# Rescheduling the attention loop: weight low-half splits move from GpSimd to VectorE, MLA shared-key copies get their own step, and one gate unit moves ahead of MLA unit 0

A Trainium2 kernel in raw Bass, reviewed for correctness before it was run.

## The reference

~~~python
import numpy as np
import jax
import jax.numpy as jnp
from jax import lax
D_MODEL = 1024
BATCH = 1
SEQ = 512
DEPTH = 2
EPS = 1e-6
ROPE_THETA = 10000.0
NEG = -1e30
TINY = 1e-30
Q_BLOCK = 128
NSA_HEADS = 8
NSA_KV_GROUPS = 2
NSA_HEAD_DIM = 64
CMP_BLOCK = 32
CMP_STRIDE = 16
CMP_HIDDEN = 4 * NSA_HEAD_DIM
SLC_BLOCK = 64
SLC_TOPK = 16
N_LOCAL_FORCED = 2
FORCE_BONUS = 1e4
SLC_Q_BLOCK = 64
WINDOW = 512
MLA_HEADS = 8
MLA_Q_LORA = 256
MLA_KV_LORA = 128
MLA_NOPE = 64
MLA_ROPE = 32
MLA_V = 64
D_FF = 4 * D_MODEL
NSA_Q_COLS = NSA_HEADS * NSA_HEAD_DIM
NSA_KV_COLS = 2 * NSA_KV_GROUPS * NSA_HEAD_DIM
NSA_GATE_COLS = 3 * NSA_HEADS
IN_SPLITS = (NSA_Q_COLS, NSA_KV_COLS, NSA_KV_COLS, NSA_KV_COLS, NSA_GATE_COLS,
             MLA_Q_LORA, MLA_KV_LORA, MLA_ROPE, D_MODEL, D_MODEL)
IN_COLS = sum(IN_SPLITS)
kernel_name = 'hybrid_nsa_mla_gated_block'
def rms_norm(x, g):
    xf = x.astype(jnp.float32)
    y = xf * lax.rsqrt(jnp.mean(xf * xf, axis=-1, keepdims=True) + EPS)
    return (y * g.astype(jnp.float32)).astype(x.dtype)
def rope(x, pos):
    d = x.shape[-1]
    inv = ROPE_THETA ** (-jnp.arange(0, d, 2, dtype=jnp.float32) / d)
    ang = pos.astype(jnp.float32)[:, None] * inv[None, :]
    cos, sin = jnp.cos(ang), jnp.sin(ang)
    x1, x2 = jnp.split(x.astype(jnp.float32), 2, axis=-1)
    out = jnp.concatenate([x1 * cos - x2 * sin, x1 * sin + x2 * cos], axis=-1)
    return out.astype(x.dtype)
def masked_softmax(s, mask):
    sf = jnp.where(mask, s.astype(jnp.float32), NEG)
    m = jnp.max(sf, axis=-1, keepdims=True)
    e = jnp.where(mask, jnp.exp(sf - m), 0.0)
    p = e / jnp.maximum(jnp.sum(e, axis=-1, keepdims=True), TINY)
    return p.astype(s.dtype)
def split_cols(t):
    offsets = np.cumsum(np.array(IN_SPLITS))[:-1].tolist()
    return jnp.split(t, offsets, axis=-1)
def overlap_matrix(n_cmp, n_slc):
    start = np.arange(n_cmp) * CMP_STRIDE
    sel = np.arange(n_slc) * SLC_BLOCK
    lo = np.maximum(start[:, None], sel[None, :])
    hi = np.minimum(start[:, None] + CMP_BLOCK, sel[None, :] + SLC_BLOCK)
    return (np.clip(hi - lo, 0, None) / CMP_BLOCK).astype(np.float32)
_gather_bg = jax.vmap(jax.vmap(lambda t, i: t[i]))
def nsa_attention(q_flat, kv_cmp, kv_slc, kv_win, gate_logits, cmp_pe, cmp_w1, cmp_w2, pos):
    B, S, _ = q_flat.shape
    G, R, hd = NSA_KV_GROUPS, NSA_HEADS // NSA_KV_GROUPS, NSA_HEAD_DIM
    scale = hd ** -0.5
    q = rope(q_flat.reshape(B, S, G, R, hd).transpose(0, 2, 3, 1, 4), pos)
    def split_kv(kv):
        a = kv.reshape(B, S, 2, G, hd).transpose(2, 0, 3, 1, 4)
        return rope(a[0], pos), a[1]
    k_c, v_c = split_kv(kv_cmp)
    k_s, v_s = split_kv(kv_slc)
    k_w, v_w = split_kv(kv_win)
    n_cmp = (S - CMP_BLOCK) // CMP_STRIDE + 1
    blk_idx = jnp.arange(n_cmp)[:, None] * CMP_STRIDE + jnp.arange(CMP_BLOCK)[None, :]
    def compress(t, j):
        tb = t[:, :, blk_idx] + cmp_pe[j]
        h = jax.nn.silu(tb.reshape(B, G, n_cmp, CMP_BLOCK * hd) @ cmp_w1[j])
        return h @ cmp_w2[j]
    kc = compress(k_c, 0)
    vc = compress(v_c, 1)
    cmp_end = jnp.arange(n_cmp) * CMP_STRIDE + CMP_BLOCK - 1
    cmp_mask = cmp_end[None, :] <= pos[:, None]
    s_cmp = jnp.einsum('bgrsd,bgnd->bgrsn', q, kc) * scale
    p_cmp = masked_softmax(s_cmp, cmp_mask)
    o_cmp = jnp.einsum('bgrsn,bgnd->bgrsd', p_cmp, vc)
    n_slc = S // SLC_BLOCK
    k_top = min(SLC_TOPK, n_slc)
    ov = jnp.asarray(overlap_matrix(n_cmp, n_slc))
    imp = jnp.einsum('bgrsn,nj->bgsj', p_cmp.astype(jnp.float32), ov)
    blk = jnp.arange(n_slc)[None, :]
    cur = (pos // SLC_BLOCK)[:, None]
    causal = blk <= cur
    forced = (blk == 0) | ((cur - blk >= 0) & (cur - blk < N_LOCAL_FORCED))
    score = jnp.where(causal, imp + jnp.where(forced, FORCE_BONUS, 0.0), NEG)
    vals, sel_idx = lax.top_k(score, k_top)
    sel_ok = vals > 0.5 * NEG
    QS = SLC_Q_BLOCK
    nq = S // QS
    qc = jnp.moveaxis(q.reshape(B, G, R, nq, QS, hd), 3, 0)
    ic = jnp.moveaxis(sel_idx.reshape(B, G, nq, QS, k_top), 2, 0)
    okc = jnp.moveaxis(sel_ok.reshape(B, G, nq, QS, k_top), 2, 0)
    pc = pos.reshape(nq, QS)
    def slc_block(args):
        qb, ib, okb, tb = args
        tok = (ib[..., None] * SLC_BLOCK + jnp.arange(SLC_BLOCK)).reshape(
            ib.shape[:-1] + (ib.shape[-1] * SLC_BLOCK,))
        kg = _gather_bg(k_s, tok)
        vg = _gather_bg(v_s, tok)
        mask = jnp.repeat(okb, SLC_BLOCK, axis=-1) & (tok <= tb[:, None])
        s = jnp.einsum('bgrqd,bgqtd->bgrqt', qb, kg) * scale
        p = masked_softmax(s, mask[:, :, None])
        return jnp.einsum('bgrqt,bgqtd->bgrqd', p, vg)
    o_slc = lax.map(slc_block, (qc, ic, okc, pc))
    o_slc = jnp.moveaxis(o_slc, 0, 3).reshape(B, G, R, S, hd)
    nb = S // Q_BLOCK
    pad = ((0, 0), (0, 0), (WINDOW, 0), (0, 0))
    band = jnp.arange(nb)[:, None] * Q_BLOCK + jnp.arange(Q_BLOCK + WINDOW)[None, :]
    kband = jnp.moveaxis(jnp.pad(k_w, pad)[:, :, band], 2, 0)
    vband = jnp.moveaxis(jnp.pad(v_w, pad)[:, :, band], 2, 0)
    kpos = band - WINDOW
    qw = jnp.moveaxis(q.reshape(B, G, R, nb, Q_BLOCK, hd), 3, 0)
    pw = pos.reshape(nb, Q_BLOCK)
    def win_block(args):
        qb, kb, vb, tq, tk = args
        diff = tq[:, None] - tk[None, :]
        mask = (tk[None, :] >= 0) & (diff >= 0) & (diff < WINDOW)
        s = jnp.einsum('bgrqd,bgkd->bgrqk', qb, kb) * scale
        p = masked_softmax(s, mask)
        return jnp.einsum('bgrqk,bgkd->bgrqd', p, vb)
    o_win = lax.map(win_block, (qw, kband, vband, pw, kpos))
    o_win = jnp.moveaxis(o_win, 0, 3).reshape(B, G, R, S, hd)
    g = jax.nn.sigmoid(gate_logits).reshape(B, S, 3, G, R).transpose(2, 0, 3, 4, 1)[..., None]
    o = g[0] * o_cmp + g[1] * o_slc + g[2] * o_win
    return o.transpose(0, 3, 1, 2, 4).reshape(B, S, NSA_HEADS * hd)
def mla_attention(cq, ckv, k_rope_raw, q_norm, kv_norm, w_uq, w_ukv, pos):
    B, S, _ = cq.shape
    H = MLA_HEADS
    dq = MLA_NOPE + MLA_ROPE
    q = (rms_norm(cq, q_norm) @ w_uq).reshape(B, S, H, dq).transpose(0, 2, 1, 3)
    q = jnp.concatenate([q[..., :MLA_NOPE], rope(q[..., MLA_NOPE:], pos)], axis=-1)
    kv = (rms_norm(ckv, kv_norm) @ w_ukv).reshape(B, S, H, MLA_NOPE + MLA_V).transpose(0, 2, 1, 3)
    k_nope, v = kv[..., :MLA_NOPE], kv[..., MLA_NOPE:]
    k_pe = rope(k_rope_raw[:, None], pos)
    k = jnp.concatenate([k_nope, jnp.broadcast_to(k_pe, (B, H, S, MLA_ROPE))], axis=-1)
    scale = dq ** -0.5
    nb = S // Q_BLOCK
    qc = jnp.moveaxis(q.reshape(B, H, nb, Q_BLOCK, dq), 2, 0)
    pc = pos.reshape(nb, Q_BLOCK)
    def blk(args):
        qb, tq = args
        s = jnp.einsum('bhqd,bhkd->bhqk', qb, k) * scale
        p = masked_softmax(s, tq[:, None] >= pos[None, :])
        return jnp.einsum('bhqk,bhkd->bhqd', p, v)
    o = jnp.moveaxis(lax.map(blk, (qc, pc)), 0, 2).reshape(B, H, S, MLA_V)
    return o.transpose(0, 2, 1, 3).reshape(B, S, H * MLA_V)
def setup_inputs(seed: int = 0) -> dict:
    key = jax.random.key(seed)
    ks = jax.random.split(key, 20)
    L = DEPTH
    hd = NSA_HEAD_DIM
    def nrm(k, shape, scale):
        return jax.random.normal(k, shape, jnp.float32) * scale
    def gain(k, shape):
        return 1.0 + nrm(k, shape, 0.02)
    return {
        'x': nrm(ks[0], (BATCH, SEQ, D_MODEL), 1.0),
        'attn_norm': gain(ks[1], (L, D_MODEL)),
        'w_in': nrm(ks[2], (L, D_MODEL, IN_COLS), D_MODEL ** -0.5),
        'cmp_pe': nrm(ks[3], (L, 2, CMP_BLOCK, hd), 0.1),
        'cmp_w1': nrm(ks[4], (L, 2, CMP_BLOCK * hd, CMP_HIDDEN), (CMP_BLOCK * hd) ** -0.5),
        'cmp_w2': nrm(ks[5], (L, 2, CMP_HIDDEN, hd), CMP_HIDDEN ** -0.5),
        'nsa_w_o': nrm(ks[6], (L, NSA_Q_COLS, D_MODEL), NSA_Q_COLS ** -0.5),
        'mla_q_norm': gain(ks[7], (L, MLA_Q_LORA)),
        'mla_kv_norm': gain(ks[8], (L, MLA_KV_LORA)),
        'mla_w_uq': nrm(ks[9], (L, MLA_Q_LORA, MLA_HEADS * (MLA_NOPE + MLA_ROPE)), MLA_Q_LORA ** -0.5),
        'mla_w_ukv': nrm(ks[10], (L, MLA_KV_LORA, MLA_HEADS * (MLA_NOPE + MLA_V)), MLA_KV_LORA ** -0.5),
        'mla_w_o': nrm(ks[11], (L, MLA_HEADS * MLA_V, D_MODEL), (MLA_HEADS * MLA_V) ** -0.5),
        'w_out': nrm(ks[12], (L, D_MODEL, D_MODEL), D_MODEL ** -0.5),
        'mlp_norm': gain(ks[13], (L, D_MODEL)),
        'w_up': nrm(ks[14], (L, D_MODEL, D_FF), D_MODEL ** -0.5),
        'w_down': nrm(ks[15], (L, D_FF, D_MODEL), D_FF ** -0.5),
        'final_norm': gain(ks[16], (D_MODEL,)),
    }
def reference(x, attn_norm, w_in, cmp_pe, cmp_w1, cmp_w2, nsa_w_o, mla_q_norm, mla_kv_norm,
              mla_w_uq, mla_w_ukv, mla_w_o, w_out, mlp_norm, w_up, w_down, final_norm):
    S = x.shape[1]
    pos = jnp.arange(S, dtype=jnp.int32)
    for l in range(DEPTH):
        xn = rms_norm(x, attn_norm[l])
        (nsa_q, kv_c, kv_s, kv_w, nsa_g, cq, ckv, k_rope_raw,
         gate_a, gate_b) = split_cols(xn @ w_in[l])
        o_a = nsa_attention(nsa_q, kv_c, kv_s, kv_w, nsa_g, cmp_pe[l], cmp_w1[l], cmp_w2[l], pos)
        o_b = mla_attention(cq, ckv, k_rope_raw, mla_q_norm[l], mla_kv_norm[l],
                            mla_w_uq[l], mla_w_ukv[l], pos)
        merged = (jax.nn.sigmoid(gate_a) * (o_a @ nsa_w_o[l])
                  + jax.nn.sigmoid(gate_b) * (o_b @ mla_w_o[l]))
        x = x + merged @ w_out[l]
        hn = rms_norm(x, mlp_norm[l])
        x = x + jnp.square(jax.nn.relu(hn @ w_up[l])) @ w_down[l]
    return rms_norm(x, final_norm)
_drawn_inputs = setup_inputs
def setup_inputs(seed=0):
    import zlib
    import numpy as np
    out = dict(_drawn_inputs(seed))
    spreads = {}
    factors = {'attn_norm': 8.0,
     'cmp_pe': 2.711,
     'mla_q_norm': 8.0,
     'mla_kv_norm': 8.0,
     'final_norm': 2.846}
    for name, (base, spread) in spreads.items():
        noise = np.random.default_rng([zlib.crc32(name.encode()), seed]).standard_normal(out[name].shape)
        drawn = base * np.exp(spread * noise) if base else spread * noise
        out[name] = jnp.asarray(drawn.astype(out[name].dtype))
    for name, factor in factors.items():
        out[name] = (out[name] * factor).astype(out[name].dtype)
    return out
~~~

## The kernel before

This version passed the check below.

Parts that the change does not touch are left out, as marked.

~~~python
from contextlib import ExitStack
import concourse.bass as bass
from concourse import mybir
F32 = mybir.dt.float32
R32 = mybir.dt.float32r
BF16 = mybir.dt.bfloat16
ACT = mybir.ActivationFunctionType
ALU = mybir.AluOpType
AX = mybir.AxisListType
P = 128
L = 2
S = 512
D = 1024
KT = D // P
QT = S // P
HD = 64
HEADS = 8
PAIRS = HEADS // 2
N_CMP = (S - 32) // 16 + 1
NC = 32
EPS = 1e-6
TINY = 1e-30
NSA_SCALE = HD ** -0.5
MLA_SCALE = 96 ** -0.5
NGATE = 2 * KT
PREFIX = [("KC", 0), ("VC", 0), ("KS", 0), ("V", 0), ("KW", 0), ("V", 1), ("Q", 0), ("CQ", 0), ("Q", 1), ("CQ", 1),
          ("W1", 0), ("CQ", 2), ("W1", 1), ("Q", 2), ("W1", 2), ("MISC", 0), ("W1", 3), ("Q", 3), ("W1", 4), ("GATE", 0),
          ("GATE", 1), ("W1", 5), ("W2K", 0), ("GATE", 2), ("W1", 6), ("GATE", 3), ("W1", 7), ("GATE", 4), ("W2V", 0)]
FIRST_GATE, EARLY = 5, 12
DURING = [("GATE", i) for i in range(FIRST_GATE, EARLY)] + [("MLA", 0)] + [("GATE", i) for i in range(EARLY, NGATE)]
LATE = [("MLA", 1), ("MLA", 2), ("WA", 0), ("MLA", 3), ("WA", 1), ("WA", 2), ("WA", 3)]
UNITS = PREFIX + DURING + LATE
UNIT = {item: u for u, item in enumerate(UNITS)}
U_WB = len(UNITS)
U_OUT = U_WB + KT // 2
U_MLP = U_OUT + KT
QUARTERS = 4
U_QUARTER = 2 * KT
NU = U_MLP + QUARTERS * U_QUARTER
SMALL_UNITS = ("W1", "W2K", "W2V")
SMALL = [u for u, item in enumerate(UNITS) if item[0] in SMALL_UNITS]
BIG = [u for u in range(NU) if u not in SMALL]
SN = {u: n for n, u in enumerate(SMALL)}
BN = {u: b for b, u in enumerate(BIG)}
NS, NB = len(SMALL), len(BIG)
BN.update({NU + b: NB + b for b in range(2)})
SMALL_AT = {("CQ", 0): [0], ("CQ", 1): [1], ("CQ", 2): [2], ("Q", 2): [3], ("MISC", 0): [4], ("Q", 3): [5],
# ... lines 48 to 53 left out
NSA_JOBS = [(t, e, br, qt) for t in range(PAIRS) for e in range(2) for br in range(2) for qt in reversed(range(QT))]
MLA_JOBS = [(t, e, 0, qt) for t in range(PAIRS) for e in range(2) for qt in reversed(range(QT))]
JOBS = NSA_JOBS + MLA_JOBS
NJ, NSA_NJ = len(JOBS), len(NSA_JOBS)
NHP = NJ // QT
NHEAD = 2 * HEADS
PT_STEP = 384
PT_LEN = 3 * PT_STEP + S
LAG_SUM, LAG_T, LAG_SPLIT, LAG_PV, LAG_O = 2, 4, 5, 7, 8
STEPS = NJ + LAG_O + 2
LATE_AT = {STEPS - 5: [0, 2], STEPS - 4: [1, 3], STEPS - 3: [4, 5]}
LATE_ROW = {m: j + 1 for m, j in ((2, NJ - 5), (3, NJ - 4), (4, NJ - 3), (5, NJ - 1))}
PROB_ROWS = [0, 1, 2, 3, 6]
PIECES = 4
FIRST_STEPS = [0, 0, 1, 1, 2, 3, 4, 5, 6, 7, 8, 9]
FILL = {i: [] for i in range(STEPS)}
FILL[10].append((("WT", 0), 0))
FILL[12].append((("WT", 1), 0))
for n in range(len(DURING) * PIECES):
    at = FIRST_STEPS[n] if n < 3 * PIECES else 11 + (n - 3 * PIECES) * 4 // 3
    FILL[at].append((DURING[n // PIECES], n % PIECES))
for item, steps in ((("MLA", 1), (65, 66, 67, 71)), (("MLA", 2), (73, 74, 75, 78)), (("WA", 0), (76, 77, 79, 80)),
                    (("MLA", 3), (81, 82, 83, 86)), (("WA", 1), (84, 85, 87, 88)), (("WA", 2), (90, 91, 93, 94)),
                    (("WA", 3), (96, 97, 98, 99))):
    for piece, i in enumerate(steps):
        FILL[i].append((item, piece))
FIRST_STEP = {item: min(i for i in FILL if (item, 0) in FILL[i]) for item in DURING + LATE}
LAST_STEP = {item: max(i for i in FILL if any(item == x for x, _ in FILL[i])) for item in DURING + LATE}
SPLIT_STEP = {}
for u in range(UNIT[DURING[0]] + 1, U_WB + 2):
    SPLIT_STEP[u] = max(FIRST_STEP[UNITS[u - 1]] if u <= U_WB else 0,
                        max([LAST_STEP.get(UNITS[v], -1) + 1 for v in BIG if v < min(u, U_WB) and (u - v) % 2 == 0], default=0))
def tile_of(item, piece):
    name, i = item
    if name == "MLA":
        return [("MQ", i, 0), ("MQ", i, 1), ("MK", i, 0), ("MV", i, 0)][piece]
    if name == "WA":
        return ("A", 2 * i + piece // 2)
    return item
def ends(item, piece):
    return not (item[0] == "GATE" and piece < PIECES - 1 or item[0] == "WA" and piece % 2 == 0)
FIRST_TILES = [("KC", 0), ("VC", 0), ("KS", 0), ("KW", 0), ("Q", 0), ("CQ", 0), ("Q", 1), ("CQ", 1), ("CQ", 2), ("Q", 2),
               ("CM", 0), ("MISC", 0), ("CB", 0), ("CB", 1), ("GT", 0), ("Q", 3), ("HT", 0), ("GATE", 0), ("GATE", 1),
               ("W2K", 0), ("GATE", 2), ("CS", 0), ("GATE", 3), ("CS", 1), ("GATE", 4), ("HT", 1), ("W2V", 0)]
ENDED = [(i, tile_of(*piece)) for i in range(STEPS) for piece in FILL[i] if ends(*piece)]
TILES = FIRST_TILES + [t for _, t in ENDED]
TILE = {t: g for g, t in enumerate(TILES)}
G_OUT = len(TILES)
G_MLP = G_OUT + KT
NG = G_MLP + QUARTERS * U_QUARTER
GFREE0 = KT + 4
EMPTY = {}
for i, t in ENDED:
    EMPTY[t] = max([i + 1] + list(EMPTY.values()))
EMPTY_AT = {i: [t for t in EMPTY if EMPTY[t] == i] for i in range(-2, STEPS + 1)}
BANK = {t: g % 4 for g, t in enumerate(FIRST_TILES)}
# ... lines 110 to 112 left out
for n, t in enumerate(shared):
    BANK[t] = (n + 1 + BANK["GATE", FIRST_GATE - 1]) % 2
LAST_BANKS = [0, 1, 4, 5]
BANKS = [BANK[t] for t in TILES] + [LAST_BANKS[n % 4] for n in range(NG - G_OUT)]
BEFORE = [max([h for h in range(g) if BANKS[h] == BANKS[g]],
              default=max([-len(LAST_BANKS)] + [h - NG for h in range(NG) if BANKS[h] == BANKS[g]])) for g in range(NG)]
LAST_T = [max(g for g, t in enumerate(FIRST_TILES) if BANK[t] == 2 + i) for i in range(2)]
ROPED = [("KC", 0), ("KS", 0), ("KW", 0), ("Q", 0), ("Q", 1), ("Q", 2), ("Q", 3)]
PR_ATTN, PR_MLP, PR_QN, PR_KVN, PR_PE, NPAR = 0, 8, 16, 18, 19, 51
QK_AFTER = [NSA_NJ // 2, NSA_NJ, NSA_NJ + 8, NSA_NJ + 16]
V_AFTER = [8, NSA_NJ // QT, NSA_NJ // QT + 2, NSA_NJ // QT + 4]
MHI, MLO = {}, {}
for i in range(STEPS):
    for t in EMPTY_AT[i] + EMPTY_AT[i - 1]:
        if (t[0] in ("MK", "MV")) == (t in EMPTY_AT[i]) and t[0] in ("MQ", "MK", "MV"):
            MHI[t] = len(MHI)
    for name, p in DURING + LATE:
        if name == "MLA" and p < 2:
            if FIRST_STEP[name, p] == i:
                MHI["PE", p] = len(MHI)
            if FIRST_STEP[name, p] == i - 1:
                MLO["PE", p] = len(MLO)
    for t in EMPTY_AT[i - 2]:
        if t[0] == "MQ":
            MLO[t] = len(MLO)
NMHI, NMLO = len(MHI), len(MLO)
AREA = 10240
class Chain:
    def __init__(self, eng, sem):
        self.eng, self.sem, self.n = eng, sem, 0
    def restart(self):
        self.eng.sem_clear(self.sem)
        self.n = 0
    def mark(self, ins):
# ... lines 147 to 150 left out
def build(nc, units, units_n, params, x_in, tables, cf32, cmasks, gates_dram, out):
    ctx = ExitStack()
    with ctx:
        def sb(name, shape, dt):
            return ctx.enter_context(nc.sbuf_tensor(name, shape, dt))
        def bank(name):
            return ctx.enter_context(nc.psum_tensor(name, [P, 512], F32))
        def sem(name):
            return ctx.enter_context(nc.semaphore(name))
# ... lines 160 to 165 left out
        with nc.sbuf_tensor("csq", [P, 3, S], F32) as csq:
            pass
        pcT = sb("pcT", [P, 2, 2, S], R32)
        with nc.sbuf_tensor("narrow", [P, 2, 2, 1024], R32) as narrow:
            with nc.sbuf_tensor("stage_n", [P, 2, 1024], F32) as stage_n:
# ... lines 171 to 174 left out
        F = sb("F", [P, 8, S], F32)
        E = sb("E", [P, 6, S], F32)
        Y = sb("Y", [P, 2, S], F32)
        rs = sb("rs", [P, S], F32)
        kpe = sb("kpe", [P, S], F32)
        rope = sb("rope", [P, 3, S], F32)
        constf = sb("constf", [P, 2, P], F32)
# ... lines 182 to 193 left out
        QS = area[:, 0:4096].rearrange("p (h n) -> p h n", h=HEADS)
        KN = area[:, 4096:8192].rearrange("p (g b c n) -> p b g c n", b=2, g=2, c=2)
        VN = area[:, 8192:10240].rearrange("p (t b g n) -> p t b g n", t=QT, b=2, g=2)
        MQ = area[:, 0:4096].rearrange("p (s e c n) -> p s e c n", s=2, e=2, c=2)
        MK = area[:, 4096:8192].rearrange("p (s e c n) -> p s e c n", s=2, e=2, c=2)
        MV = [pcT[:, 0, :, :].rearrange("p c n -> p (c n)").rearrange("p (t e n) -> p t e n", t=QT, e=2),
              area[:, 8192:9216].rearrange("p (t e n) -> p t e n", t=QT, e=2)]
        H = area[:, 0:8192].rearrange("p (c m n) -> p c m n", c=2, m=KT)
        PT = area_b[:, :].rearrange("p (s c n) -> p s c n", s=2, c=2)
        TB = area_b[:, 0:4096].rearrange("p (k j c n) -> p k j c n", k=2, j=16, c=2)
        HK = area_b[:, 4096:4352].rearrange("p (c j n) -> p c j n", c=2, j=2)
        kcmp = area_b[:, S + PT_STEP:S + PT_STEP + 4 * NC].rearrange("p (c n) -> p c n", c=2)
        HV = area_b[:, 4352:5376].rearrange("p (c j g n) -> p c j g n", c=2, j=2, g=2)
# ... lines 207 to 211 left out
        G = [bank("G0"), bank("G1")]
        SB = [bank("S0"), bank("S1")]
        TP = [bank("T0"), bank("T1")]
        O = [bank("O0"), bank("O1")]
        PS = G + TP + O
# ... lines 217 to 221 left out
        tbf = E[:, 3:5, :].rearrange("p a n -> p (a n)")
        half_out = [E[:, 4, :], E[:, 5, :], Y[:, 0, :], Y[:, 1, :], rs[:, :], kpe[:, :], E[:, 0, :], E[:, 1, :]]
        xs = [E[:, 0, :], E[:, 1, :], E[:, 2, :], E[:, 3, :], E[:, 4, :], E[:, 5, :], rs[:, :], kpe[:, :]]
        turned = SB[0:1] + TP + G + O + SB[1:2]
        final = [F[:, 4, :], F[:, 5, :], F[:, 6, :], F[:, 7, :], F[:, 0, :], F[:, 1, :], Y[:, 0, :], Y[:, 1, :]]
# ... lines 227 to 236 left out
        def split_rounded(eng, l, u, f=0):
            if u in SN:
                eng.wait_ge(s_whin, l * NS + (SN[u] + 1))
            else:
                eng.wait_ge(s_whi, l * NB + f * U_QUARTER + (BN[u] + 1))
        def split_done(eng, l, u, f=0):
            if u in SN:
                eng.wait_ge(s_wlon[SN[u] % 2], l * (NS // 2) + (SN[u] // 2 + 1))
# ... lines 245 to 315 left out
        s_ohi, s_ofree, s_olo = sems("s_ohi", "s_ofree", "s_olo")
        s_mready, s_mhi, s_mlo = sems("s_mready", "s_mhi", "s_mlo")
        s_mab, s_mg, s_mghi, s_mglo = sems("s_mab", "s_mg", "s_mghi", "s_mglo")
        s_hsq, s_hhi, s_hlo = sems("s_hsq", "s_hhi", "s_hlo")
# ... lines 320 to 326 left out
        def _(sp):
# ... lines 328 to 340 left out
            for l in range(L):
                for u in range(U_MLP):
# ... lines 343 to 347 left out
                    if u in BN:
                        split_done(sp, l, u)
                        load(l * NB + (BN[u] + 2), BN[u] % 2)
                    elif SN[u] < NS - 2:
                        split_done(sp, l, u)
                        load_narrow(l * NS + (SN[u] + 2), SN[u] % 2)
                with sp.Fori(0, QUARTERS * KT) as i:
# ... lines 355 to 367 left out
        def _(pool):
# ... lines 369 to 375 left out
            for l in range(L):
# ... lines 377 to 384 left out
                def scale(j):
# ... lines 386 to 389 left out
                    pool.tensor_scalar(p, p, rsum[:, j % 8:j % 8 + 1], gt[:, qt, col:col + 1] if j < NSA_NJ else 1.0,
                                       ALU.mult, ALU.mult).then_inc(s_scl, 1)
                def split_lo(u):
                    split_rounded(pool, l, u)
                    pool.tensor_tensor(wslot(u)[:, 1, :], staged(u), wslot(u)[:, 0, :], ALU.subtract)\
                        .then_inc(s_wlo[BN[u] % 2], 1)
                def store_gate(i):
                    pool.wait_ge(s_ty, l * NGATE + (i + 1))
                    pool.sem_inc(s_stand, 1)
                    pool.dma_start(gates_dram[i], Y[:, i % 2, :]).then_inc(s_gst[i % 2], 16)
                def output_rest(n, scaled):
                    half_ = slice(64 * (n % 2), 64 * (n % 2) + 64)
                    pool.wait_ge(s_scl, l * NJ + scaled)
                    pool.wait_ge(s_ofree, l * NHEAD + (n + 1))
                    pool.tensor_tensor(o_place(n, 1), F[half_, 5, :], F[half_, 4, :], ALU.add)\
                        .then_inc(s_olo, 1)
                    pool.wait_ge(s_olo, l * NHEAD + (n + 1))
                def mla_key_rest(p, scaled):
                    pool.wait_ge(s_scl, l * NJ + scaled)
                    u = max(v for v in SPLIT_STEP if SPLIT_STEP[v] <= FIRST_STEP["MLA", p])
                    split_done(pool, l, u)
                    pool.wait_ge(s_mhi, l * NMHI + (MHI["PE", p] + 1))
                    pool.tensor_tensor(MK[64:128, p % 2, :, 1, :], kpe[64:128, :].unsqueeze(1).broadcast_to([64, 2, S]),
                                       MK[64:128, p % 2, :, 0, :], ALU.subtract).then_inc(s_mlo, 1)
                    pool.wait_ge(s_mlo, l * NMLO + (MLO["PE", p] + 1))
                def mla_query_rest(p, e):
                    pool.wait_ge(s_mhi, l * NMHI + (MHI["MQ", p, e] + 1))
                    pool.tensor_tensor(MQ[:, p % 2, e, 1, :], E[:, e, :], MQ[:, p % 2, e, 0, :], ALU.subtract)\
                        .then_inc(s_mlo, 1)
                def load_gate(m):
                    pool.wait_ge(s_gst[m % 2], l * (16 * KT) + 16 * (m // 2 + 1))
                    if m < 2:
                        pool.wait_ge(s_clo, l * 3 + 3)
# ... lines 423 to 426 left out
                def load_late_gate(m):
# ... lines 428 to 433 left out
                        pool.wait_ge(s_mab, l * KT + (m - 5))
                    pool.sem_inc(s_stand, 1)
                    pool.dma_start(late_gate[m % 6], gates_dram[KT + m]).then_inc(s_gld[m % 6], 16)
                split_lo(UNIT["V", 0])
                for br in range(2):
                    key_rest(br)
                pool.wait_ge(s_kl, l * 2 + 2)
                pool.wait_ge(s_csq, l * 3 + 2)
                pool.tensor_tensor(csq[:, 0, :], csq[:, 0, :], csq[:, 1, :], ALU.add).then_inc(s_csum, 1)
                for i in range(FIRST_GATE):
                    store_gate(i)
                for i in range(STEPS):
                    for u in SPLIT_STEP:
                        if SPLIT_STEP[u] == i - 1:
                            split_lo(u)
                    if i % 2 == 0 and 0 <= i - LAG_SUM < NJ:
                        scale(i - LAG_SUM)
                        scale(i - LAG_SUM + 1)
                    j = i - LAG_O - 2
                    if 0 <= j < NJ - 1 and closes(j) is not None:
                        done = [u for u in SPLIT_STEP if SPLIT_STEP[u] < i]
                        if done:
                            split_done(pool, l, max(done))
                        output_rest(closes(j), min((i - LAG_SUM) // 2 * 2 + 2, NJ))
                    for p in range(2):
                        if FIRST_STEP["MLA", p] == i - 1:
                            mla_key_rest(p, (i - LAG_SUM) // 2 * 2 + 2)
                    for m in range(KT):
                        if EMPTY["A", m] == i + 4:
                            load_gate(m)
                    for t in EMPTY_AT[i - 2]:
                        if t[0] == "GATE":
                            store_gate(t[1])
                        if t[0] == "MQ":
                            mla_query_rest(t[1], t[2])
                    for m in LATE_AT.get(i, []):
                        load_late_gate(m)
                for u in range(U_WB + 2, U_OUT + 1):
                    split_lo(u)
                    if u - U_WB - 2 < 2:
                        load_late_gate(6 + u - U_WB - 2)
# ... lines 475 to 489 left out
        def _(act):
# ... lines 491 to 526 left out
            for l in range(L):
# ... lines 528 to 577 left out
                def swap_key():
                    act.wait_ge(s_pe1, l + 1)
                    act.activation(F[64:96, 6, :], kpe[96:128, :], ACT.Copy)
                    act.activation(F[96:128, 6, :], kpe[64:96, :], ACT.Copy).then_inc(s_swap, 1)
                def c_square(c):
                    emptied(("CQ", c))
# ... lines 584 to 639 left out
                    act.wait_ge(s_pv, l * NHP + (j // QT + 1))
                    if n >= 2:
                        act.wait_ge(s_olo, l * NHEAD + (n - 1))
                    if n == 6:
                        act.wait_ge(s_wused, l * NU + (UNIT["GATE", NGATE - 1] + 1 + WUSED0))
                    act.activation(F[half_, 4, :], O[n % 2][64:128, :], ACT.Copy)
                    act.activation(o_place(n, 0), O[n % 2][0:64, :], ACT.Copy).then_inc(s_ohi, 1)
                def gate_tanh(i):
                    emptied(("GATE", i))
                    act.activation(Y[:, i % 2, :], Y[:, i % 2, :], ACT.Tanh, scale=0.5).then_inc(s_ty, 1)
                def mla_begin(p):
                    act.wait_ge(s_scores, l * NJ + QK_AFTER[p])
                    if p < 2:
                        for e in range(2):
                            ins = act.activation(MK[64:128, p, e, 0, :], kpe[64:128, :], ACT.Copy)
                        ins.then_inc(s_mhi, 1)
                def mla_q(p, e):
                    emptied(("MQ", p, e))
                    act.activation(MQ[:, p % 2, e, 0, :], E[:, e, :], ACT.Copy).then_inc(s_mhi, 1)
                def mla_k(p):
                    act.wait_ge(s_mready, l * 12 + (3 * p + 3))
                    for e in range(2):
                        ins = act.activation(MK[0:64, p % 2, e, 0, :], g_tile(("MK", p, 0))[64 * e:64 * e + 64, :], ACT.Copy)
                    ins.then_inc(s_mhi, 1)
                def mla_v(p):
                    act.wait_ge(s_pv, l * NHP + V_AFTER[p])
                    act.wait_ge(s_wused, l * NU + (UNIT["MLA", p] + 1 + WUSED0))
                    src = g_tile(("MV", p, 0))[:, :].rearrange("p (a n) -> p a n", n=HD)
                    act.activation(MV[p % 2][:, :, :, 0:HD].rearrange("p t e n -> p (t e) n"), src, ACT.Copy)\
                        .then_inc(s_mhi, 1)
                act.wait_ge(s_init, 2)
                if l == 0:
# ... lines 672 to 679 left out
                for u, item in enumerate(PREFIX):
                    name, i = item
                    if name == "VC":
                        spread(l * 2)
                        swap(0)
                    if 0 < u and u in BN and item != ("GATE", FIRST_GATE - 1) and (l, u) != (0, 1):
                        if name == "KW":
                            k_hi(0)
# ... lines 688 to 732 left out
                for i in range(STEPS):
                    if 0 <= i - LAG_SPLIT < NJ:
                        probs_hi(i - LAG_SPLIT)
                    for t in EMPTY_AT[i]:
                        if t[0] == "MK":
                            mla_k(t[1])
                        if t[0] == "MV":
                            mla_v(t[1])
                    for t in EMPTY_AT[i]:
                        if t[0] == "WT":
                            compressed_hi(t[1])
# ... lines 744 to 749 left out
                    if i == 3:
                        vc_hi()
                    for t in EMPTY_AT[i]:
                        pass
                    for t in EMPTY_AT[i - 1]:
                        if t[0] == "GATE":
                            gate_tanh(t[1])
                        if t[0] == "MQ":
                            mla_q(t[1], t[2])
                    j = i - LAG_O
                    if 0 <= j < NJ and closes(j) is not None:
                        output_hi(j, closes(j))
                    for u in SPLIT_STEP:
                        if SPLIT_STEP[u] == i:
                            split_hi(l, u)
                    for p in range(PAIRS):
                        if FIRST_STEP["MLA", p] == i:
                            mla_begin(p)
                    if 10 <= i < 13:
                        c_hi(i - 10)
                for m in range(KT):
                    if m % 2 == 0:
                        split_hi(l, U_WB + m // 2 + 2)
                    act.wait_ge(s_mg, l * KT + (m + 1))
                    act.activation(H[:, 0, m, :], F[:, 6 + m % 2, :], ACT.Copy).then_inc(s_mghi, 1)
                for m in range(KT):
                    split_hi(l, U_OUT + m + 2)
                    square(l * 2 + 1, m, l * NG + (G_OUT + m + 1 + GFREE0), par[:, PR_MLP + m:PR_MLP + m + 1])
                def up(f):
                    for m in range(KT):
                        if isinstance(f, int) and m == 0:
# ... lines 781 to 806 left out
        def _(dve):
            chain = Chain(dve, s_dvec)
            def split_lo(l, u, f=0):
                split_rounded(dve, l, u, f)
                dve.tensor_tensor(wslot(u)[:, 1, :], staged(u), wslot(u)[:, 0, :], ALU.subtract)\
# ... lines 812 to 844 left out
            for m in range(KT):
# ... lines 846 to 849 left out
                if m == 1:
                    split_rounded(dve, 0, 0)
                    second_lo(0).then_inc(s_wlo[0], 1)
            split_lo(0, 1)
            for m in range(KT - 1):
                row_sum(0, m)
            for l in range(L):
# ... lines 857 to 908 left out
                def key_products():
                    own(("MISC", 0))
                    dve.tensor_tensor(kpe[64:128, :], E[64:128, 5, :], tabM[64:128, :], ALU.mult).then_inc(s_pe1, 1)
                def key_sum():
                    dve.wait_ge(s_swap, l + 1)
                    dve.tensor_tensor(kpe[64:128, :], kpe[64:128, :], F[64:128, 6, :], ALU.add).then_inc(s_kpe, 1)
                def nsa_gates():
                    dve.wait_ge(s_tg, l + 1)
# ... lines 917 to 1019 left out
                def output_lo(n):
# ... lines 1021 to 1024 left out
                    if n == NHEAD - 1:
                        dve.wait_ge(s_ofree, l * NHEAD + NHEAD)
                        dve.wait_ge(s_olo, l * NHEAD + (NHEAD - 1))
                        dve.tensor_tensor(o_place(n, 1), F[half_, 5, :], F[half_, 4, :], ALU.add).then_inc(s_olo, 1)
                def mla_rotate(p, e):
                    if p > 0:
                        dve.wait_ge(s_mlo, l * NMLO + (MLO["MQ", p - 1, e] + 1))
                    dve.wait_ge(s_mready, l * 12 + (3 * p + e + 1))
                    dve.tensor_tensor(E[:, e, :], g_tile(("MQ", p, e))[:, :], tabM, ALU.mult).then_inc(s_gfree, 1)
                def gated_half(m):
                    if m % 2 == 0:
# ... lines 1036 to 1043 left out
                    if m == 5:
                        dve.wait_ge(s_mlo, l * NMLO + (MLO["PE", 1] + 1))
                    if m >= 6:
                        dve.wait_ge(s_mlo, l * NMLO + (MLO["MQ", 3, m - 6] + 1))
                    dve.scalar_tensor_tensor(half_out[m], E[:, 2 + m % 2, :], 1.0, g_tile(("A", m))[:, :], ALU.add,
                                             ALU.mult).then_inc(s_gfree, 1)
                def mla_k(p):
                    dve.wait_ge(s_mhi, l * NMHI + (MHI["MK", p, 0] + 1))
                    for e in range(2):
                        ins = dve.tensor_tensor(MK[0:64, p % 2, e, 1, :], g_tile(("MK", p, 0))[64 * e:64 * e + 64, :],
                                                MK[0:64, p % 2, e, 0, :], ALU.subtract)
                    ins.then_inc(s_gfree, 1)
                def mla_v(p):
                    dve.wait_ge(s_mhi, l * NMHI + (MHI["MV", p, 0] + 1))
                    src = g_tile(("MV", p, 0))[:, :].rearrange("p (a n) -> p a n", n=HD)
                    both = MV[p % 2][:, :, :, :].rearrange("p t e n -> p (t e) n")
# ... lines 1060 to 1071 left out
                if l == 0:
                    split_lo(l, BIG[2])
                dve.wait_ge(s_par, l + 1)
                norm_diagonals(l * 2)
                if l == 0:
                    masks()
                else:
                    split_lo(l, BIG[2])
                for u, item in enumerate(PREFIX):
                    name, i = item
# ... lines 1082 to 1085 left out
                    if name in ("KS", "V", "KW"):
                        split_lo(l, BIG[BN[u] + 2])
                    if item in ROPED:
                        cosines(ROPED.index(item))
# ... lines 1090 to 1107 left out
                    if name == "GATE":
                        if i >= 2:
                            dve.wait_ge(s_gst[i % 2], l * (16 * KT) + 16 * (i // 2))
                        evac(item, item, Y[:, i % 2, :])
                    if 0 < u and u in BN and item != ("GATE", FIRST_GATE - 1) and name not in ("VC", "KS", "V", "KW"):
                        split_lo(l, BIG[BN[u] + 2])
                    if name == "KS":
                        blocks(0)
# ... lines 1116 to 1141 left out
                    if item == ("GATE", 0):
                        split_lo(l, UNIT["W2K", 0])
                        q_lo(3)
                    if item == ("W1", 7):
                        hidden_sum(1)
                        hidden(1)
                    if item in (("GATE", 3), ("GATE", 4)):
                        compressed_max(i - 3)
                    for n in SMALL_AT.get(item, []):
                        split_lo(l, SMALL[n])
                dve.wait_ge(s_maskrow, l + 1)
                for i in range(STEPS):
                    if i < NJ:
                        max_of(i)
                    if i % 2 == 0 and 0 <= i - LAG_SUM < NJ:
                        sums_of(i - LAG_SUM)
                    if 0 <= i - LAG_SPLIT < NJ:
                        probs_lo(i - LAG_SPLIT)
                    if i == 0:
                        hidden_lo(1)
                    if i == 3:
                        vc_lo()
                    for t in EMPTY_AT[i]:
                        name = t[0]
                        if name == "WT":
                            compressed_lo(t[1])
                        if name == "GATE":
                            dve.wait_ge(s_gst[t[1] % 2], l * (16 * KT) + 16 * (t[1] // 2))
                            evac(t, t, Y[:, t[1] % 2, :])
                        if name == "MQ":
                            mla_rotate(t[1], t[2])
                        if name == "MK":
                            mla_k(t[1])
                        if name == "MV":
                            mla_v(t[1])
                        if name == "A":
                            gated_half(t[1])
                    j = i - LAG_O - 1
                    if 0 <= j < NJ and closes(j) is not None:
                        output_lo(closes(j))
                    if 3 <= i < 9:
                        compressed_weights((i - 3) // 3, (i - 3) % 3)
                    if 11 <= i < 14:
                        c_lo(i - 11)
                for m in range(KT):
                    if m % 2 == 0:
                        dve.wait_ge(s_first, l * 8 + (4 + m // 2 + 1))
                    else:
                        dve.wait_ge(s_wused, l * NU + (U_WB + m // 2 + 1 + WUSED0))
                    late_gate_here(dve, l, m)
                    dve.scalar_tensor_tensor(F[:, 4 + m % 2, :], late_gate[m % 6], 1.0, b_tile(m)[:, :], ALU.add, ALU.mult)\
                        .then_inc(s_mab, 1)
                    if m > 0:
                        merged_lo(m - 1)
                    if m == KT - 2:
                        split_lo(l, U_OUT + 1)
                    dve.wait_ge(s_mab, l * KT + (m + 1))
                    own(("A", m))
                    dve.tensor_tensor(F[:, 6 + m % 2, :], F[:, 4 + m % 2, :], half_out[m], ALU.add).then_inc(s_mg, 1)
                merged_lo(KT - 1)
                for m in range(KT):
                    dve.wait_ge(s_wused, l * NU + (U_OUT + m + 1 + WUSED0))
                    dve.scalar_tensor_tensor(x[:, m, :], last_tile(m)[:, :], 0.5, x[:, m, :], ALU.mult, ALU.add)\
                        .then_inc(s_gfree, 1)
                    split_lo(l, U_OUT + m + 2)
                    norm_sum(l * 2 + 1, m, par[:, PR_MLP + m:PR_MLP + m + 1])
                def up(f):
                    for m in range(KT):
                        if isinstance(f, int) and m == 0:
                            norm_diagonals(l * 2 + 1)
                            split_lo(l, U_MLP + m + 2, f)
                            dve.wait_ge(s_rs, l * 2 + 2)
                        dve.wait_ge(s_wused, l * NU + f * U_QUARTER + (U_MLP + m + 1 + WUSED0))
                        dve.scalar_tensor_tensor(Y[:, m % 2, :], last_tile(m)[:, :], 0.0, rs[:, :], ALU.max, ALU.mult)\
                            .then_inc(s_gfree, 1)
                        if not (isinstance(f, int) and m == 0):
                            split_lo(l, U_MLP + m + 2, f)
                        dve.wait_ge(s_hhi, l * (QUARTERS * KT) + f * KT + (m + 1))
                        dve.wait_ge(s_hsq, l * (QUARTERS * KT) + f * KT + (m + 1))
                        dve.tensor_tensor(H[:, 1, m, :], F[:, m % 2, :], H[:, 0, m, :], ALU.subtract).then_inc(s_hlo, 1)
                def down(f, k, splits=True):
                    dve.wait_ge(s_wused, l * NU + f * U_QUARTER + (U_MLP + KT + k + 1 + WUSED0))
                    dve.tensor_tensor(x[:, k, :], x[:, k, :], last_tile(k)[:, :], ALU.add).then_inc(s_gfree, 1)
                    if splits:
                        split_lo(l, U_MLP + KT + k + 2, f)
                up(0)
                with dve.Fori(0, QUARTERS - 1) as f:
# ... lines 1229 to 1242 left out
                if l < L - 1:
                    split_lo(l, NU + 1)
            dve.wait_ge(s_rms, L * 2 + 1)
            dve.reciprocal(rc[:, 0, :], rc[:, 1, :]).then_inc(s_rec, 1)
# ... lines 1247 to 1251 left out
        def _(pe):
# ... lines 1253 to 1275 left out
            for l in range(L):
                def unit(u):
                    split_done(pe, l, u)
                def free(t):
                    pe.wait_ge(s_gfree, l * NG + (BEFORE[TILE[t]] + 1 + GFREE0))
# ... lines 1281 to 1396 left out
                def mla(p, piece):
                    u = UNIT["MLA", p]
                    if piece == 0:
                        pe.wait_ge(s_clo, l * 3 + 3)
                        unit(u)
                    free(tile_of(("MLA", p), piece))
                    dst = g_tile(tile_of(("MLA", p), piece))
                    if piece < 2:
                        for k in range(2):
# ... lines 1406 to 1458 left out
                def products(i):
# ... lines 1460 to 1465 left out
                                            start=c == 0, stop=c == 1, skip_group_check=True)
                    else:
                        a, b = lambda c: MQ[:, t % 2, e, c, qt * P:w], lambda c: MK[:, t % 2, e, c, 0:w]
                        pe.matmul(dst, a(0), b(0), start=True, stop=False, skip_group_check=True)
                        pe.matmul(dst, a(0), b(1), start=False, stop=False, skip_group_check=True)
                        ins = pe.matmul(dst, a(1), b(0), start=False, stop=True, skip_group_check=True)
                    return ins
                def scores(i):
                    t, e, br, qt = JOBS[i]
                    if i >= 2:
                        pe.wait_ge(s_max, l * NJ + (i - 1))
                    if i >= NSA_NJ and qt == QT - 1:
                        pe.wait_ge(s_mlo, l * NMLO + (MLO["MQ", t, e] + 1))
                        emptied(("MK", t, 0))
                    products(i).then_inc(s_scores, 1)
                def turn(j):
                    pe.wait_ge(s_scl, l * NJ + (j + 1))
                    if j >= 2:
                        pe.wait_ge(s_plo, l * NJ + (j - 1))
                    else:
                        pe.wait_ge(s_gfree, l * NG + (LAST_T[j] + 1 + GFREE0))
                    for kt in range(JOBS[j][3] + 1):
                        ins = pe.transpose(TP[j % 2][:, kt * P:(kt + 1) * P], prob(j, S)[:, kt * P:(kt + 1) * P], ident)
                    ins.then_inc(s_trans, 1)
                def values(j):
# ... lines 1491 to 1527 left out
                def between(item, piece):
                    name, i = item
                    if name == "GATE":
                        gate(i, piece)
                    elif name == "MLA":
                        mla(i, piece)
                    elif name == "WA":
# ... lines 1535 to 1594 left out
                def up(f):
                    for m in range(KT):
                        u = U_MLP + m
                        split_done(pe, l, u, f)
                        pe.wait_ge(s_gfree, l * NG + f * U_QUARTER + (G_MLP + m + 1 + GFREE0 - 4))
                        before = None
# ... lines 1601 to 1607 left out
                def down(f):
                    for m in range(KT):
                        u = U_MLP + KT + m
                        split_done(pe, l, u, f)
                        pe.wait_ge(s_gfree, l * NG + f * U_QUARTER + (G_MLP + KT + m + 1 + GFREE0 - 4))
                        tile(last_tile(m)[:, :], u, H,
# ... lines 1614 to 1725 left out
def kernel(**inputs):
# ... lines 1727 to 1738 left out
    ins = {k: nc.dram_tensor(k, v.shape, mb.dt.from_np(v.dtype), kind="ExternalInput").ap() for k, v in arrays.items()}
    gates = nc.dram_tensor("gates", (2 * KT, P, S), mb.dt.float32, kind="Internal").ap()
    out = nc.dram_tensor("out", (KT, P, S), mb.dt.float32, kind="ExternalOutput").ap()
# ... lines 1742 to 1746 left out
~~~

## The change

The change takes load off GpSimd in the attention steps by giving the low-half weight splits there to VectorE. That also lets GpSimd drop its waits for its own splits. The copy of the shared rotary key into `MK` is decoupled from the start of each MLA unit through `KEY_STEP`, and the `MHI`/`MLO` count tables and the score wait are rebuilt to match. `mla_rotate` runs earlier in its VectorE step, and gate 12 is computed before MLA unit 0, so that the first MLA projections start when the buffers they reuse are already free.

~~~diff
--- before.py
+++ after.py
@@ -25,9 +25,9 @@
 NGATE = 2 * KT
 PREFIX = [("KC", 0), ("VC", 0), ("KS", 0), ("V", 0), ("KW", 0), ("V", 1), ("Q", 0), ("CQ", 0), ("Q", 1), ("CQ", 1),
           ("W1", 0), ("CQ", 2), ("W1", 1), ("Q", 2), ("W1", 2), ("MISC", 0), ("W1", 3), ("Q", 3), ("W1", 4), ("GATE", 0),
           ("GATE", 1), ("W1", 5), ("W2K", 0), ("GATE", 2), ("W1", 6), ("GATE", 3), ("W1", 7), ("GATE", 4), ("W2V", 0)]
-FIRST_GATE, EARLY = 5, 12
+FIRST_GATE, EARLY = 5, 13
 DURING = [("GATE", i) for i in range(FIRST_GATE, EARLY)] + [("MLA", 0)] + [("GATE", i) for i in range(EARLY, NGATE)]
 LATE = [("MLA", 1), ("MLA", 2), ("WA", 0), ("MLA", 3), ("WA", 1), ("WA", 2), ("WA", 3)]
 UNITS = PREFIX + DURING + LATE
 UNIT = {item: u for u, item in enumerate(UNITS)}
@@ -82,8 +82,9 @@
 SPLIT_STEP = {}
 for u in range(UNIT[DURING[0]] + 1, U_WB + 2):
     SPLIT_STEP[u] = max(FIRST_STEP[UNITS[u - 1]] if u <= U_WB else 0,
                         max([LAST_STEP.get(UNITS[v], -1) + 1 for v in BIG if v < min(u, U_WB) and (u - v) % 2 == 0], default=0))
+KEY_STEP = [FIRST_STEP["MLA", 0] + 6, FIRST_STEP["MLA", 1] + 4]
 def tile_of(item, piece):
     name, i = item
     if name == "MLA":
         return [("MQ", i, 0), ("MQ", i, 1), ("MK", i, 0), ("MV", i, 0)][piece]
@@ -125,14 +126,13 @@
 for i in range(STEPS):
     for t in EMPTY_AT[i] + EMPTY_AT[i - 1]:
         if (t[0] in ("MK", "MV")) == (t in EMPTY_AT[i]) and t[0] in ("MQ", "MK", "MV"):
             MHI[t] = len(MHI)
-    for name, p in DURING + LATE:
-        if name == "MLA" and p < 2:
-            if FIRST_STEP[name, p] == i:
-                MHI["PE", p] = len(MHI)
-            if FIRST_STEP[name, p] == i - 1:
-                MLO["PE", p] = len(MLO)
+    for p in range(2):
+        if KEY_STEP[p] == i:
+            MHI["PE", p] = len(MHI)
+        if KEY_STEP[p] == i - 1:
+            MLO["PE", p] = len(MLO)
     for t in EMPTY_AT[i - 2]:
         if t[0] == "MQ":
             MLO[t] = len(MLO)
 NMHI, NMLO = len(MHI), len(MLO)
@@ -405,10 +405,8 @@
                         .then_inc(s_olo, 1)
                     pool.wait_ge(s_olo, l * NHEAD + (n + 1))
                 def mla_key_rest(p, scaled):
                     pool.wait_ge(s_scl, l * NJ + scaled)
-                    u = max(v for v in SPLIT_STEP if SPLIT_STEP[v] <= FIRST_STEP["MLA", p])
-                    split_done(pool, l, u)
                     pool.wait_ge(s_mhi, l * NMHI + (MHI["PE", p] + 1))
                     pool.tensor_tensor(MK[64:128, p % 2, :, 1, :], kpe[64:128, :].unsqueeze(1).broadcast_to([64, 2, S]),
                                        MK[64:128, p % 2, :, 0, :], ALU.subtract).then_inc(s_mlo, 1)
                     pool.wait_ge(s_mlo, l * NMLO + (MLO["PE", p] + 1))
@@ -442,22 +440,16 @@
                 pool.tensor_tensor(csq[:, 0, :], csq[:, 0, :], csq[:, 1, :], ALU.add).then_inc(s_csum, 1)
                 for i in range(FIRST_GATE):
                     store_gate(i)
                 for i in range(STEPS):
-                    for u in SPLIT_STEP:
-                        if SPLIT_STEP[u] == i - 1:
-                            split_lo(u)
                     if i % 2 == 0 and 0 <= i - LAG_SUM < NJ:
                         scale(i - LAG_SUM)
                         scale(i - LAG_SUM + 1)
                     j = i - LAG_O - 2
                     if 0 <= j < NJ - 1 and closes(j) is not None:
-                        done = [u for u in SPLIT_STEP if SPLIT_STEP[u] < i]
-                        if done:
-                            split_done(pool, l, max(done))
                         output_rest(closes(j), min((i - LAG_SUM) // 2 * 2 + 2, NJ))
                     for p in range(2):
-                        if FIRST_STEP["MLA", p] == i - 1:
+                        if KEY_STEP[p] == i - 1:
                             mla_key_rest(p, (i - LAG_SUM) // 2 * 2 + 2)
                     for m in range(KT):
                         if EMPTY["A", m] == i + 4:
                             load_gate(m)
@@ -648,12 +640,12 @@
                     emptied(("GATE", i))
                     act.activation(Y[:, i % 2, :], Y[:, i % 2, :], ACT.Tanh, scale=0.5).then_inc(s_ty, 1)
                 def mla_begin(p):
                     act.wait_ge(s_scores, l * NJ + QK_AFTER[p])
-                    if p < 2:
-                        for e in range(2):
-                            ins = act.activation(MK[64:128, p, e, 0, :], kpe[64:128, :], ACT.Copy)
-                        ins.then_inc(s_mhi, 1)
+                def mla_key_hi(p):
+                    for e in range(2):
+                        ins = act.activation(MK[64:128, p, e, 0, :], kpe[64:128, :], ACT.Copy)
+                    ins.then_inc(s_mhi, 1)
                 def mla_q(p, e):
                     emptied(("MQ", p, e))
                     act.activation(MQ[:, p % 2, e, 0, :], E[:, e, :], ACT.Copy).then_inc(s_mhi, 1)
                 def mla_k(p):
@@ -764,8 +756,10 @@
                             split_hi(l, u)
                     for p in range(PAIRS):
                         if FIRST_STEP["MLA", p] == i:
                             mla_begin(p)
+                        if p < 2 and KEY_STEP[p] == i:
+                            mla_key_hi(p)
                     if 10 <= i < 13:
                         c_hi(i - 10)
                 for m in range(KT):
                     if m % 2 == 0:
@@ -1154,8 +1148,11 @@
                     if i < NJ:
                         max_of(i)
                     if i % 2 == 0 and 0 <= i - LAG_SUM < NJ:
                         sums_of(i - LAG_SUM)
+                    for t in EMPTY_AT[i]:
+                        if t[0] == "MQ":
+                            mla_rotate(t[1], t[2])
                     if 0 <= i - LAG_SPLIT < NJ:
                         probs_lo(i - LAG_SPLIT)
                     if i == 0:
                         hidden_lo(1)
@@ -1167,10 +1164,8 @@
                             compressed_lo(t[1])
                         if name == "GATE":
                             dve.wait_ge(s_gst[t[1] % 2], l * (16 * KT) + 16 * (t[1] // 2))
                             evac(t, t, Y[:, t[1] % 2, :])
-                        if name == "MQ":
-                            mla_rotate(t[1], t[2])
                         if name == "MK":
                             mla_k(t[1])
                         if name == "MV":
                             mla_v(t[1])
@@ -1178,8 +1173,11 @@
                             gated_half(t[1])
                     j = i - LAG_O - 1
                     if 0 <= j < NJ and closes(j) is not None:
                         output_lo(closes(j))
+                    for u in SPLIT_STEP:
+                        if SPLIT_STEP[u] == i - 1:
+                            split_lo(l, u)
                     if 3 <= i < 9:
                         compressed_weights((i - 3) // 3, (i - 3) % 3)
                     if 11 <= i < 14:
                         c_lo(i - 11)
@@ -1474,9 +1472,9 @@
                     t, e, br, qt = JOBS[i]
                     if i >= 2:
                         pe.wait_ge(s_max, l * NJ + (i - 1))
                     if i >= NSA_NJ and qt == QT - 1:
-                        pe.wait_ge(s_mlo, l * NMLO + (MLO["MQ", t, e] + 1))
+                        pe.wait_ge(s_mlo, l * NMLO + (max(MLO["MQ", t, e], MLO["PE", min(t, 1)]) + 1))
                         emptied(("MK", t, 0))
                     products(i).then_inc(s_scores, 1)
                 def turn(j):
                     pe.wait_ge(s_scl, l * NJ + (j + 1))
~~~

## The check

The check is the build for the chip, then a run in the instruction-level simulator with its race detector on. The run must end, and the outputs must be finite and agree with the reference within bounds. The ways it can end:

A. it passes
B. a data race: two accesses to the same memory (SBUF, PSUM or DRAM) that nothing orders, a PSUM bank conflict among them
C. a semaphore race: a wait that different increments can meet, or an increment or clear that is not ordered with a wait and can change what the wait sees
D. deadlock or hang: instructions wait on each other for ever, whether the build finds the cycle, the simulator stops, or the run times out
E. NaN or inf turns up in an output or on the way
F. wrong values: finite, but they differ from the reference by more than the check allows
G. a read of memory that was never written or still holds another tile's data, or an access out of bounds
H. the build refuses the kernel: no space, an operand or instruction that the hardware rules do not allow, or a check of the builder such as low-precision accumulation
I. the chip stops the program with an error

## The review, before the run

**Schedule with real numbers.** NJ is 96 and STEPS is 106. With EARLY = 13, GATE 12 fills at steps 32, 33, 35, 36 and MLA 0 at 37, 39, 40, 41. MLA 1 stays at 65, 66, 67, 71. So `KEY_STEP` = [43, 69].

**Deadlock from splits on VectorE.** VectorE splits unit u at the end of step SPLIT_STEP[u]+1.
- For units 30 to 47 the split steps on VectorE are 1, 3, 7, 12, 17, 22, 28, 33, 38, 44, 49, 54, 66, 74, 80, 82, 88, 91.
- First uses on TensorE are 2, 6, 11, 16, 21, 27, 32, 37, 43, 48, 53, 65, 73, 76, 81, 84, 90, 96. Each is later; the tightest are unit 30 (1 against 2) and unit 44 (80 against 81).
- Units 48 and 49 split at 97 and 101, inside the loop.
- The new VectorE wait is on `s_whi`, that is, ScalarE's `split_hi` one step earlier. That follows TensorE's use of the slot's earlier unit at or before step SPLIT_STEP[u]. Nothing in that chain needs VectorE beyond its current place.

**`s_wlo` with two incrementing engines.** VectorE now covers the units split in the loop, up to U_WB+1, and GpSimd resumes at U_WB+2. GpSimd's increment for U_WB+2 waits for `s_whi`. The slot's earlier unit must have been used, and therefore awaited through `split_done`, before that. Increments on each parity stay ordered. Staging reuse is still held by `split_done(sp, l, u)`.

**`s_mhi` counts.** ScalarE's order is MQ00 (39), MK0 then MQ01 (41), MV0 (42), PE0 (43), MQ10 (67), MK1 then MQ11 (68), PE1 (69), MV1 (72). The table yields the same order, 18 per layer.

**`s_mlo` counts.** GpSimd's order is MQ00 (40), MQ01 (42), PE0 (44), MQ10 (68), MQ11 (69), PE1 (70), then the rest, 10 per layer.
- The key rest now comes after its pair's MQ rests, so the old MQ-only score wait would be too weak. `max(MLO["MQ", t, e], MLO["PE", min(t, 1)]) + 1` gives 3 for pair 0 and 6 for pair 1.
- Scores 64 and 72 need GpSimd steps 44 and 70, both earlier.
- `gated_half(5)`, which overwrites `kpe`, waits for count 6, after PE1.

**`MK` over `KN`.** `mla_key_hi` follows `mla_begin` in ScalarE's stream, so the 32 and 64 score waits still precede the write. Pair 1 writes slot 1 while pair 0's scores read slot 0. The low half is ordered by `s_mhi`.

**`mla_rotate` earlier.** It needs TensorE's piece from step i-1. For p > 0 it also waits for the previous pair's MQ rest, which is several steps old. E[:, 0] and E[:, 1] are first rewritten at step 38 instead of 33, so old readers have more distance. No two tiles share an EMPTY step (…37, 38, 40, 41, 42, 48…), so the single `s_gfree` count keeps TILES order for the MLA tiles.

**PSUM banks.** Moving GATE 12 past four MLA tiles keeps the two-bank alternation. MQ01 at 39 follows GATE 12, emptied at 37. MV at 41 follows MQ01, emptied at 40. GATE 13 at 43 follows MK, emptied at 41. `free` enforces each.

**GpSimd's lost waits.** `split_done` before `output_rest` and `mla_key_rest` waited for GpSimd's own splits, which no longer exist in the loop. The key rest waits for `s_scl` 44 and 70, already issued in the same step and later than the MQ rests. An MQ rest just before `output_rest` occurred in the old version too (76 to 77).

**Least trust.** GpSimd no longer learns of ScalarE's and TensorE's progress through `split_rounded`, and unseen code could have leaned on that. Up to step 96 `scale` should still track VectorE through the sums. At step 101, before the late gate loads, `output_rest` waits for `s_ofree` from VectorE step 100, after `gated_half(7)`. TensorE's read of the output low halves should have its own `s_olo` wait, but that line is not shown.

**Numerics and build.** The arithmetic, shapes and dtypes are unchanged; only the engine differs. `split_lo(l, u)` matches VectorE's signature.

Chances: A 86%, B 5%, C 2%, D 4%, E 0.5%, F 1%, G 0.5%, H 0.5%, I 0.5%.

Forecast: A.

## The result

The version failed with a data race.

~~~text
RaceCondition: Serialization hazard (Pool instruction with Q7 core 4 reading SBUF partitions 64-79 then Pool instruction with Q7 core 0 reading SBUF partitions 64-79): the earlier instruction is Pool instruction #77 and engine Pool is only synchronized with Pool instructions through #76 when the current instruction issues; two Q7 cores both reading, or both writing, the same 16 SBUF partitions at the same time can corrupt data and hang the Pool engine (seen on trn2 hardware). Make the Pool engine wait for the earlier instruction's completion before it issues the current one.
Earlier instruction:
I-562 :  PL TensorTensor wait:S[s_mhi]>=1 out=[dt.float32r@area_set+512:[[10240, 128], [1, 512]]] in=[dt.float32@E_set:[[3072, 128], [1, 512]], dt.float32r@area_set:[[10240, 128], [1, 512]]] op=AluOpType.subtract  update:S[s_mlo]++1
Current instruction:
I-565 :  PL TensorTensor wait:S[s_ofree]>=4 out=[dt.float32r@on_set+198656:[[3072, 64], [1, 512]]] in=[dt.float32@F_set+264704:[[4096, 64], [1, 512]], dt.float32@F_set+264192:[[4096, 64], [1, 512]]] op=AluOpType.add  update:S[s_olo]++1
~~~

## The repair

A later version passed the same check. Against the failing version:

~~~diff
--- before.py
+++ after.py
@@ -398,18 +398,22 @@
                     pool.sem_inc(s_stand, 1)
                     pool.dma_start(gates_dram[i], Y[:, i % 2, :]).then_inc(s_gst[i % 2], 16)
                 def output_rest(n, scaled):
                     half_ = slice(64 * (n % 2), 64 * (n % 2) + 64)
                     pool.wait_ge(s_scl, l * NJ + scaled)
                     pool.wait_ge(s_ofree, l * NHEAD + (n + 1))
                     pool.tensor_tensor(o_place(n, 1), F[half_, 5, :], F[half_, 4, :], ALU.add)\
                         .then_inc(s_olo, 1)
                     pool.wait_ge(s_olo, l * NHEAD + (n + 1))
+                def rests_done(i):
+                    rests = [MLO[t] for t in MLO if t[0] == "MQ" and EMPTY[t] + 2 < i]
+                    if rests:
+                        pool.wait_ge(s_mlo, l * NMLO + (max(rests) + 1))
                 def mla_key_rest(p, scaled):
                     pool.wait_ge(s_scl, l * NJ + scaled)
                     pool.wait_ge(s_mhi, l * NMHI + (MHI["PE", p] + 1))
                     pool.tensor_tensor(MK[64:128, p % 2, :, 1, :], kpe[64:128, :].unsqueeze(1).broadcast_to([64, 2, S]),
                                        MK[64:128, p % 2, :, 0, :], ALU.subtract).then_inc(s_mlo, 1)
                     pool.wait_ge(s_mlo, l * NMLO + (MLO["PE", p] + 1))
                 def mla_query_rest(p, e):
                     pool.wait_ge(s_mhi, l * NMHI + (MHI["MQ", p, e] + 1))
                     pool.tensor_tensor(MQ[:, p % 2, e, 1, :], E[:, e, :], MQ[:, p % 2, e, 0, :], ALU.subtract)\
@@ -440,21 +444,23 @@
                 pool.tensor_tensor(csq[:, 0, :], csq[:, 0, :], csq[:, 1, :], ALU.add).then_inc(s_csum, 1)
                 for i in range(FIRST_GATE):
                     store_gate(i)
                 for i in range(STEPS):
                     if i % 2 == 0 and 0 <= i - LAG_SUM < NJ:
                         scale(i - LAG_SUM)
                         scale(i - LAG_SUM + 1)
                     j = i - LAG_O - 2
                     if 0 <= j < NJ - 1 and closes(j) is not None:
+                        rests_done(i)
                         output_rest(closes(j), min((i - LAG_SUM) // 2 * 2 + 2, NJ))
                     for p in range(2):
                         if KEY_STEP[p] == i - 1:
+                            rests_done(i)
                             mla_key_rest(p, (i - LAG_SUM) // 2 * 2 + 2)
                     for m in range(KT):
                         if EMPTY["A", m] == i + 4:
                             load_gate(m)
                     for t in EMPTY_AT[i - 2]:
                         if t[0] == "GATE":
                             store_gate(t[1])
                         if t[0] == "MQ":
                             mla_query_rest(t[1], t[2])
~~~

## Which parts matter

Each of these was run through the same check:

- only the part of the repair at lines 407 to 407 (from `def mla_key_rest(p, scaled):`) of the failing version: failed with a data race, as before
- the repair without its part at lines 449 to 449 (from `output_rest(closes(j), min((i - LAG_SUM) // 2 * 2 + 2, NJ))`) of the failing version: failed with a data race, as before
- the repair without its part at lines 452 to 452 (from `mla_key_rest(p, (i - LAG_SUM) // 2 * 2 + 2)`) of the failing version: passed the check

## Why

**The fault.** GpSimd issues `output_rest` for head 3 right after `mla_query_rest` for MLA pair 0, and nothing makes it wait for the first to finish. The two instructions use different buffers. What clashes is which Q7 core serves which SBUF partitions.

I-562 is `mla_query_rest(0, 0)`. It waits for `s_mhi` 1, writes `area` at offset 512 (that is, `MQ[:, 0, 0, 1, :]`), and spans 128 partitions. I-565 is `output_rest` with n = 3, because it waits for `s_ofree` 4 in layer 0. Its line `half_ = slice(64 * (n % 2), 64 * (n % 2) + 64)` gives partitions 64 to 127. The message agrees: 264704 = 64·4096 + 5·512, which is `F[64:, 5, :]`. By the message, core 4 reads partitions 64-79 for the first instruction and core 0 reads them for the second.

**The timing.** With `EARLY` = 13, MLA 0 is item 8 of `DURING`. Its first piece falls at 11 + (32 − 12)·4 // 3 = 37, so `EMPTY` is 38 and the query rest is issued at the end of step 40. `closes` is not printed. With eight NSA jobs per head, head 3 ends at job 31, so its `output_rest` runs at step 41.

Step 41 is odd and issues no `scale`. Its wait uses `scaled` = (41 − 2) // 2·2 + 2 = 40, which is met by `scale(39)` at the start of step 40. That is the Pool instruction just before the query rest, so Pool is synchronized "through #76" while I-562 is #77. The `s_ofree` wait does not cover I-562.

With `EARLY` = 12, the same pieces began at 32 and 33 and the rests were issued at steps 35 and 36. The `s_scl` wait for 40 at step 41 then covered both, since `scale(39)` came later in Pool's order.

**Parts of the change that did not cause it.** The deleted `split_done` before `output_rest` would not have covered I-562 in the new schedule. The newest split with `SPLIT_STEP` below 41 has step 37, so GpSimd would have issued it at step 38, before step 40. This is counted, not run. By the same count, moving the splits and moving `mla_rotate` have no part in this pair of instructions.

**The repair.** `rests_done(41)` selects query rests with `EMPTY[t] + 2 < 41`. That includes the one at 40, so Pool waits for its `s_mlo` increment before it issues `output_rest`. This is a real completion wait on the earlier instruction, so it is a cure and does not merely silence the check.

The runs of parts agree:
- The definition alone still fails, since nothing calls it.
- The repair without the call before `output_rest` still fails.
- The repair without the call before `mla_key_rest` passes. Key rests run at steps 44 and 70, both even, so fresh scales precede them. Their `s_scl` waits (44 and 70) already cover the query rests at 42 and 69.

**Why the neighbouring case was harmless.** Query rests at 76 and 84 are also followed, uncovered, by `output_rest` at 77 and 85. Counting four MLA jobs per head, these are n = 8 and n = 10. Both are even, so both read partitions 0 to 63. If core 0 serves an operand's first 16 partitions, as the message shows for I-565, each core there reads only its own partitions. `o_place` is not printed, so the write side is not counted here. The old version had the 76 to 77 pair and passed.

**Not settled.** Whether setting `EARLY` back to 12 alone would pass was not run.

## On a chip

Probably harmful: the tool message says that two Q7 cores reading the same 16 partitions at once "can corrupt data and hang the Pool engine (seen on trn2 hardware)". The Trainium skill's GPSIMD Engine Reference supports the overlap, since a core starts the next Pool instruction as soon as its own share is done, but the harm from two reads rests on the message alone, and so does core 0 serving partitions 64-79, which that page gives to core 4.

## The review in hindsight

The step that went wrong is "An MQ rest just before `output_rest` occurred in the old version too (76 to 77)." It took that pair as a precedent for every such pair without looking at the partitions. At 76 to 77 the head is n = 8 and `half_` is 0 to 63. At the new place it is n = 3 and `half_` is 64 to 127.

The review had already counted "MQ00 (40)". It then checked the removed waits only for the key rest. Counting `output_rest` the same way gives step 41 with `scaled` = 40, met by `scale(39)`, which sits just before the query rest in Pool's order.

No printed line states the two-core rule, but two visible lines hinted at it. `output_rest` and `mla_key_rest`, both of which can start at partition 64, each end with Pool waiting on its own semaphore: `pool.wait_ge(s_olo, l * NHEAD + (n + 1))` and the matching `s_mlo` wait. Such self-waits show that Pool order alone was not being relied on after them. The same question was owed for the instruction in front of them.

The deadlock and semaphore counts were sound. The doubt under "Least trust" was about other engines' progress, whereas the fault was between two Pool instructions.

## What to carry to other kernels

When Pool work is moved in time, list the neighbours of every Pool instruction that does not start at partition 0, and find for each the wait that proves the earlier Pool instructions complete. Separate buffers are not enough, because the checker also objects when two Q7 cores read the same 16 partitions. A wait on an own count covers only the instructions up to the one that met it, so count which one that is on odd and even trips. A similar pair that passed is a precedent only if its partition ranges match too.
